# Hybrid block: gated linear attention, latent attention and squared-ReLU feed-forward layer

A Trainium2 kernel in Tile, and a series of changes to it. Each change is traced through the code, then its result is given.

The kernel takes 512 tokens of width 1024 through a layer norm, gated linear attention and latent softmax attention, a gated merge, and a squared-ReLU feed-forward part with two more layer norms. Weights stream through `pump`: DMAs fill `wraw`, ScalarE and VectorE split each block into a high and a low F32R part, and TensorE sums three products per block in PSUM. Generators such as `gla_levels`, `gla_out` and `mla_head` are advanced by `tick` between the matmul groups, which fixes the order in which the code writes its tiles. Tiles come from tagged pools: tags `A` (24 slots) and `C` (8) for large tiles, `B` (22) for scratch, and `mm` and `px` with four PSUM slots each. Dependencies tracked per tile order the engines, and a slot passes to its next tile only when all accesses of the former one are done.

## The inputs

The reference program's inputs, by name, type and shape:

~~~text
x: float32 [1, 512, 1024]
positions: int32 [1, 512]
ln_in_g: float32 [1024]
ln_in_b: float32 [1024]
w_in: float32 [1, 1024, 5840]
w_gla_a2: float32 [1, 16, 512]
b_gla_a2: float32 [1, 512]
gla_norm_g: float32 [1, 1024]
w_o_gla: float32 [1, 1024, 1024]
q_a_norm_g: float32 [1, 384]
w_q_b: float32 [1, 384, 1536]
kv_a_norm_g: float32 [1, 256]
w_kv_b: float32 [1, 256, 2048]
w_o_mla: float32 [1, 1024, 1024]
b_gate: float32 [1, 2048]
w_out: float32 [1, 1024, 1024]
ln1_g: float32 [1, 1024]
ln1_b: float32 [1, 1024]
w_ff1: float32 [1, 1024, 4096]
w_ff2: float32 [1, 4096, 1024]
ln2_g: float32 [1, 1024]
ln2_b: float32 [1, 1024]
~~~

## The kernel

This version passes the check below.

~~~python
import math
from contextlib import ExitStack
import numpy as np
import concourse.bass as bass
import concourse.tile as tile
from concourse import mybir
from concourse._compat import with_exitstack
F32 = mybir.dt.float32
F32R = mybir.dt.float32r
BF = mybir.dt.bfloat16
I32 = mybir.dt.int32
U8 = mybir.dt.uint8
AF = mybir.ActivationFunctionType
ALU = mybir.AluOpType
AX = mybir.AxisListType
P = 128
T = 512
D = 1024
NT = T // P
NK = D // P
LN_EPS = 1e-5
RMS_EPS = 1e-6
GH = 4
HV = 256
MH = 8
QR = 384
KVR = 256
NOPE = 128
ROPE = 64
HQ = NOPE + ROPE
DFF = 4 * D
ALPHA = 2.0 ** 0.25
C_Q, C_K, C_V, C_R, C_A, C_G = 0, 512, 1024, 2048, 3072, 3792
LAT = 720
LQ = 16
LKV = 400
LKR = 656
MAGIC = 12582912.0
TWO_PI_1 = 6.28125
TWO_PI_2 = 0.0019350051879882812
TWO_PI_3 = 2.0 * math.pi - TWO_PI_1 - TWO_PI_2
PI_F = float(np.nextafter(np.float32(math.pi), np.float32(0.0)))
LEVELS = (1, 2, 4, 8, 16, 32, 64)
PACK_A = P + 2 * NK
PACK_B = 3 + 2 + NK + GH + 2 * NK + 2 * NK + P + 32
@with_exitstack
def tile_hybrid_block(ctx: ExitStack, tc: tile.TileContext, I, out, dbg=None):
    nc = tc.nc
    dbg = dbg or {}
    consts = ctx.enter_context(tc.tile_pool(name="consts", bufs=1))
    wp = ctx.enter_context(tc.tile_pool(name="wp", bufs=3))
    pa = ctx.enter_context(tc.tile_pool(name="pa", bufs=32))
    pb = ctx.enter_context(tc.tile_pool(name="pb", bufs=22))
    sm = ctx.enter_context(tc.tile_pool(name="sm", bufs=4))
    pm = ctx.enter_context(tc.tile_pool(name="pm", bufs=4, space=bass.MemoryType.PSUM))
    px = ctx.enter_context(tc.tile_pool(name="px", bufs=4, space=bass.MemoryType.PSUM))
    uid = [0]
    def nm(s):
        uid[0] += 1
        return f"{s}_{uid[0]}"
    TAG_C = ('h0', 'qn', 'PT1', 'res', 'bc', 'hid1')
    def A(shape, dt=F32, n="a"):
        return pa.tile(shape, dt, tag="C" if n in TAG_C else "A", bufs=8 if n in TAG_C else 24, name=nm(n))
    def B(shape, dt=F32, n="b"):
        return pb.tile(shape, dt, tag="B", name=nm(n))
    def S(shape, dt=F32, n="s"):
        return sm.tile(shape, dt, tag=n, name=nm(n))
    def MM(n="mm"):
        return pm.tile([P, T], F32, tag="mm", name=nm(n))
    def PX(shape=(P, T), dt=F32, n="px"):
        return px.tile(list(shape), dt, tag="px", name=nm(n))
    def f(ap):
        return ap.bitcast(F32)
    act = nc.scalar.activation
    vtt = nc.vector.tensor_tensor
    vts = nc.vector.tensor_scalar
    stt = nc.vector.scalar_tensor_tensor
    gtt = nc.gpsimd.tensor_tensor
    mm = nc.tensor.matmul
    def bcast_row(name):
        t = A([P, D], F32, "bc")
        src = I[name]
        nc.scalar.dma_start(t, bass.AP(tensor=src.tensor, offset=src.offset, ap=[[0, P], [1, D]]))
        return t
    def split(src, hi, lo, scale=None):
        if scale is None:
            act(hi, src, AF.Copy)
            return vtt(lo, src, f(hi), op=ALU.subtract)
        else:
            act(hi, src, AF.Copy, scale=scale)
            return stt(lo, src, scale, f(hi), op0=ALU.mult, op1=ALU.subtract)
    ca = consts.tile([P, PACK_A], F32, name="ca")
    nc.scalar.dma_start(ca, I["c_pack_a"])
    xt = []
    def load_x(*tts):
        for tt in tts:
            t = A([P, D], F32, "x")
            for c in (slice(0, T), slice(T, D)) if tt == 0 else (slice(0, D),):
                nc.sync.dma_start(t[:, c], I["x"][tt * P:(tt + 1) * P, c])
            xt.append(t)
    load_x(0, 1)
    ident = ca[:, 0:P]
    g_in = ca[:, P:P + NK]
    b_in = ca[:, P + NK:P + 2 * NK]
    mhalf = consts.tile([P, 8], F32, name="mhalf")
    nc.vector.memset(mhalf, -0.5)
    identr = consts.tile([P, P], F32R, name="identr")
    identb = consts.tile([P, P], BF, name="identb")
    negb = consts.tile([P, P], BF, name="negb")
    stream = []
    st = {"dma": 0, "spl": 0}
    DMA_AHEAD, SPLIT_AHEAD = 2, 1
    def plan(name, c0, n, k_lo=0, k_hi=None, heads=None, res=False):
        w = I[name]
        K = w.shape[0] // P
        k_hi = K if k_hi is None else k_hi
        idx = []
        for k0 in range(k_lo, k_hi, 2):
            nk = min(2, k_hi - k0)
            if heads is None:
                src = w.rearrange("(k p) n -> p k n", p=P)
                dmas = [(slice(0, nk), src[:, k0:k0 + nk, c0:c0 + n], None)]
            else:
                hw, h0, nh = heads
                src = w.rearrange("(k p) (h c) -> p k h c", p=P, c=hw)
                cw = n // nh
                dmas = [(kk, src[:, k0 + kk, h0:h0 + nh, c0:c0 + cw], cw) for kk in range(nk)]
            idx.append(len(stream))
            stream.append({"dmas": dmas, "nk": nk, "n": n, "res": res})
        return {"idx": idx, "nk": k_hi - k_lo}
    def pump(i):
        while st["dma"] < min(len(stream), i + 1 + DMA_AHEAD):
            e = stream[st["dma"]]
            raw = wp.tile([P, 2, T], F32, tag="wraw", name=nm("wraw"))
            for sl, src, cw in e["dmas"]:
                dst = raw[:, sl, :e["n"]]
                if cw is not None:
                    dst = dst.rearrange("p (h c) -> p h c", c=cw)
                nc.sync.dma_start(dst, src)
            e["raw"] = raw
            st["dma"] += 1
        while st["spl"] < min(len(stream), i + 2 + SPLIT_AHEAD):
            e = stream[st["spl"]]
            if st["spl"] > i + SPLIT_AHEAD and not e["res"]:
                break
            nk, n = e["nk"], e["n"]
            if e["res"]:
                hi, lo = A([P, 2, T], F32R, "whr"), A([P, 2, T], F32R, "wlr")
            else:
                hi = wp.tile([P, 2, T], F32R, tag="whi", bufs=2, name=nm("whi"))
                lo = wp.tile([P, 2, T], F32R, tag="wlo", bufs=2, name=nm("wlo"))
            raw = e.pop("raw")
            st["ins"] = act(hi[:, :nk, :n], raw[:, :nk, :n], AF.Copy)
            vtt(lo[:, :nk, :n], raw[:, :nk, :n], f(hi[:, :nk, :n]), op=ALU.subtract)
            e["w"] = (hi, lo)
            st["spl"] += 1
    def weights(pl, k):
        i = pl["idx"][k // 2]
        pump(i)
        hi, lo = stream[i]["w"]
        return hi[:, k % 2, :], lo[:, k % 2, :]
    active = []
    def spawn(g):
        active.append(g)
        return g
    def step(g):
        try:
            next(g)
        except StopIteration:
            active.remove(g)
    WID = [2]
    def tick(width):
        for g in list(active[:width or WID[0]]):
            step(g)
    def finish(*gs):
        while any(g in active for g in gs):
            for g in list(active):
                if g in gs:
                    step(g)
    def gemm_fm(pl, xs, n, evac, width=None, toks=slice(0, T), accs=None):
        na = n // P
        accs = accs or [MM() for _ in range(na)]
        for k in range(pl["nk"]):
            hi, lo = weights(pl, k)
            xh, xl = xs[k][:, 0, toks], xs[k][:, 1, toks]
            first, last = k == 0, k == pl["nk"] - 1
            for a in range(na):
                c = slice(a * P, (a + 1) * P)
                o = accs[a][:, toks]
                mm(o, hi[:, c], xh, start=first, stop=False)
                mm(o, hi[:, c], xl, start=False, stop=False)
                mm(o, lo[:, c], xh, start=False, stop=last)
            if not last:
                tick(width)
        if evac is not None:
            for a in range(na):
                evac(a, accs[a])
                if a == na // 2 - 1:
                    pump(pl["idx"][-1] + 1)
        tick(width)
        return accs
    def gemm_tm(pls, xs, n, evac, width=None, tts=range(NT), guard=None):
        accs = {}
        share = n <= 256 and len(pls) == 1 and len(tts) == NT
        nk = pls[0]["nk"]
        for k in range(nk):
            ws = [weights(pl, k) for pl in pls]
            first, last = k == 0, k == nk - 1
            for tt in tts:
                c = slice(tt * P, (tt + 1) * P)
                xh, xl = xs[k][:, 0, c], xs[k][:, 1, c]
                for j, (hi, lo) in enumerate(ws):
                    if first:
                        if share and tt % 2:
                            accs[tt, j] = accs[tt - 1, j][:, 256:]
                        else:
                            accs[tt, j] = MM()
                    o = accs[tt, j][:, :n]
                    opens = first and not (share and tt % 2)
                    mm(o, xh, hi[:, :n], start=opens, stop=False, skip_group_check=share)
                    mm(o, xh, lo[:, :n], start=False, stop=False, skip_group_check=share)
                    mm(o, xl, hi[:, :n], start=False, stop=last, skip_group_check=share)
            if not last:
                tick(width)
        if guard:
            guard()
        todo = [(tt, j) for tt in tts for j in range(len(pls))]
        for i, (tt, j) in enumerate(todo):
            evac(tt, j, accs[tt, j])
            if i == len(todo) // 2 - 1:
                pump(pls[-1]["idx"][-1] + 1)
        tick(width)
    half = LAT // 2
    PL = {}
    for i in range(2):
        PL["lat", i] = plan("w_in", C_A + i * half, half, res=True)
    PL["q"] = plan("w_in", C_Q, T)
    PL["k"] = plan("w_in", C_K, T)
    for hp in range(2):
        PL["v", hp] = plan("w_in", C_V + hp * T, T)
        PL["r", hp] = plan("w_in", C_R + hp * T, T)
    def plan_qr(g):
        PL["qr", g] = plan("w_q_b", NOPE, 4 * ROPE, heads=(HQ, 4 * g, 4))
    for br in range(2):
        for mb in range(2):
            PL["g", br, mb] = plan("w_in", C_G + br * D + mb * T, T)
        plan_qr(br)
    def plan_pair(pr):
        PL["qn", pr] = plan("w_q_b", 0, 2 * P, heads=(HQ, 2 * pr, 2))
        PL["kn", pr] = plan("w_kv_b", 0, 2 * P, heads=(2 * P, 2 * pr, 2))
        PL["mv", pr] = plan("w_kv_b", P, 2 * P, heads=(2 * P, 2 * pr, 2))
    PL["yg", 0] = plan("w_o_gla", 0, T)
    plan_pair(0)
    PL["yg", 1] = plan("w_o_gla", T, T)
    plan_pair(1)
    plan_pair(2)
    plan_pair(3)
    for mb in range(2):
        PL["ym", mb] = plan("w_o_mla", mb * T, T)
    def plan_zip(key, specs):
        pls = [{"idx": [], "nk": 8} for _ in specs]
        for k0 in range(0, 8, 2):
            for j, (name, c0, kb, res) in enumerate(specs):
                pls[j]["idx"] += plan(name, c0, T, kb + k0, kb + k0 + 2, res=res)["idx"]
        PL[key] = pls
    plan_zip("out", [("w_out", 0, 0, True), ("w_out", T, 0, True)])
    FC = (12, 12, 8)
    fb = 0
    for ci, nb in enumerate(FC):
        for b in range(nb // 4):
            PL["f1", ci, b] = plan("w_ff1", (fb + 4 * b) * P, T, res=(ci == 0 and b == 0))
        if ci < 2:
            for nh in range(2):
                PL["f2", ci, nh] = plan("w_ff2", nh * T, T, fb, fb + nb)
        else:
            plan_zip("f2last", [("w_ff2", 0, fb, True), ("w_ff2", T, fb, True)])
        fb += nb
    def ln_rows(src, dst, mv, on_act=False):
        bst = S([P, 2, 6], F32, "bst")
        for j in range(2):
            nc.vector.bn_stats(bst[:, j, :], src[:, j * T:(j + 1) * T])
        nc.vector.bn_aggr(mv, bst)
        vts(mv[:, 1:2], mv[:, 1:2], LN_EPS, None, op0=ALU.add)
        gtt(mv[:, 1:2], mv[:, 1:2], mhalf[:, 0:1], op=ALU.pow)
        if on_act:
            nmr = S([P, 1], F32, "nmr")
            stt(nmr, mv[:, 0:1], -1.0, mv[:, 1:2], op0=ALU.mult, op1=ALU.mult)
            act(dst, src, AF.Identity, scale=mv[:, 1:2], bias=nmr)
        else:
            vts(dst, src, mv[:, 0:1], mv[:, 1:2], op0=ALU.subtract, op1=ALU.mult)
    def ln_transpose(rows, g, b, outs, hf, alt=False, n="h0"):
        tk = slice(hf * 256, (hf + 1) * 256)
        for k in range(NK):
            if len(outs) <= k:
                outs.append(A([P, 2, T], F32R, n))
            p = MM() if alt and k in (4, 5) else PX()
            for i in range(2):
                nc.tensor.transpose(p[:, i * P:(i + 1) * P], rows[2 * hf + i][:, k * P:(k + 1) * P], ident)
            tmp = B([P, 256], F32, "lnt")
            act(outs[k][:, 0, tk], p[:, :256], AF.Identity, scale=g[:, k:k + 1], bias=b[:, k:k + 1])
            if alt and k % 2:
                act(tmp, p[:, :256], AF.Identity, scale=g[:, k:k + 1], bias=b[:, k:k + 1])
            else:
                vts(tmp, p[:, :256], g[:, k:k + 1], b[:, k:k + 1], op0=ALU.mult, op1=ALU.add)
            yield vtt(outs[k][:, 1, tk], tmp, f(outs[k][:, 0, tk]), op=ALU.subtract)
    mvin = consts.tile([P, NT, 2], F32, name="mvin")
    hT = []
    def ln_in0():
        for tt in range(2):
            ln_rows(xt[tt], xt[tt], mvin[:, tt, :], on_act=tt == 0)
        yield from ln_transpose(xt, g_in, b_in, hT, 0, alt=True)
    pump(-1)
    last_in = list(ln_in0())[6]
    act(identr, ident, AF.Copy)
    act(identb, ident, AF.Copy)
    cb = consts.tile([P, PACK_B], F32, name="cb")
    nc.scalar.dma_start(cb, I["c_pack_b"])
    cut = np.cumsum([0, 3, 2, NK, GH, 2 * NK, NK, NK, P, 32]).tolist()
    qag, kvg, glg, bga, bgt, ln1g, ln1b, neg, invf = [cb[:, cut[i]:cut[i + 1]] for i in range(9)]
    posi = consts.tile([P, NT], I32, name="posi")
    nc.scalar.dma_start(posi, I["positions"].rearrange("(t p) -> p t", p=P))
    lmask = consts.tile([P, len(LEVELS), 64], U8, name="lmask")
    lmi = B([P, len(LEVELS), 64], I32, "lmi")
    nc.scalar.dma_start(lmi, I["c_lmask"])
    wa2 = B([80, T], F32, "wa2")
    nc.gpsimd.memset(wa2, 0.0)
    for i in range(3):
        nc.scalar.dma_start(wa2[32 * i:32 * i + 16, :], I["w_gla_a2"])
    hbg = consts.tile([P, 2 * NK], F32, name="hbg")
    cs2 = consts.tile([P, NT, ROPE], F32, name="cs2")
    sn2 = consts.tile([P, NT, ROPE], F32, name="sn2")
    def prep():
        with tc.issue_after(last_in.ins):
            vts(hbg, bgt, 0.5, None, op0=ALU.mult)
            nc.vector.tensor_copy(negb, neg)
            nc.vector.tensor_copy(lmask, lmi)
        posf = consts.tile([P, NT], F32, name="posf")
        with tc.issue_after(last_in.ins):
            nc.vector.tensor_copy(posf, posi)
        ang = B([P, NT, 32], F32, "ang")
        for tt in range(NT):
            vts(ang[:, tt, :], invf, posf[:, tt:tt + 1], None, op0=ALU.mult)
        yield
        angs = []
        for sh in (0.0, 0.25):
            kq = B([P, NT, 32], F32, "kq")
            vts(kq, ang, 1.0 / (2.0 * math.pi), sh, op0=ALU.mult, op1=ALU.add)
            vts(kq, kq, MAGIC, None, op0=ALU.add)
            vts(kq, kq, MAGIC, None, op0=ALU.subtract)
            r = B([P, NT, 32], F32, "rr")
            stt(r, kq, -TWO_PI_1, ang, op0=ALU.mult, op1=ALU.add)
            stt(r, kq, -TWO_PI_2, r, op0=ALU.mult, op1=ALU.add)
            stt(r, kq, -TWO_PI_3, r, op0=ALU.mult, op1=ALU.add)
            vts(r, r, sh * 2.0 * math.pi, PI_F, op0=ALU.add, op1=ALU.min)
            vts(r, r, -PI_F, None, op0=ALU.max)
            angs.append(r)
            yield
        act(sn2[:, :, 32:], angs[0], AF.Sin)
        act(cs2[:, :, :32], angs[1], AF.Sin)
        nc.vector.tensor_copy(cs2[:, :, 32:], cs2[:, :, :32])
        vts(sn2[:, :, :32], sn2[:, :, 32:], -1.0, None, op0=ALU.mult)
        yield
    def rope(src, cs, sn, dst, tmp, tmp2):
        vtt(tmp, src, cs, op=ALU.mult)
        vtt(tmp2[..., 0:32], src[..., 32:64], sn[..., 0:32], op=ALU.mult)
        vtt(tmp2[..., 32:64], src[..., 0:32], sn[..., 32:64], op=ALU.mult)
        gtt(dst, tmp, tmp2, op=ALU.add)
    lat = [None] * NT
    def ev_lat(i):
        def e(a, j, ps):
            if lat[a] is None:
                lat[a] = A([P, LAT], F32, "lat")
            if (a + i) % 2 == 0:
                nc.vector.tensor_copy(lat[a][:, i * half:(i + 1) * half], ps[:, :half])
            else:
                act(lat[a][:, i * half:(i + 1) * half], ps[:, :half], AF.Copy)
        return e
    QK = [None] * GH
    def ev_q(a, ps):
        QK[a] = A([P, 2, T], F32, "qk")
        act(QK[a][:, 1, :], ps, AF.Copy, scale=P ** -0.5)
    def ev_k(a, ps):
        nc.vector.tensor_copy(QK[a][:, 0, :], ps)
    qlT, ckT, GL, KKs = [], [], [], []
    aT = B([80, T], F32R, "aT")
    wa = B([80, T], F32R, "wa")
    def rms_T(c0, n, g, outs):
        ss = S([P, NT], F32, "ss")
        for tt in range(NT):
            j = B([P, T], F32, "sqj")
            with tc.issue_after(st["ins"].ins):
                act(j[:, :n], lat[tt][:, c0:c0 + n], AF.Square, accum_out=ss[:, tt:tt + 1])
        vts(ss, ss, 1.0 / n, RMS_EPS, op0=ALU.mult, op1=ALU.add)
        rs = S([P, NT], F32, "rs")
        gtt(rs, ss, mhalf[:, :NT], op=ALU.pow)
        yield
        for tt in range(NT):
            vts(lat[tt][:, c0:c0 + n], lat[tt][:, c0:c0 + n], rs[:, tt:tt + 1], None, op0=ALU.mult)
        yield
        for k in range(n // P):
            p = PX()
            for tt in range(NT):
                nc.tensor.transpose(p[:, tt * P:(tt + 1) * P], lat[tt][:, c0 + k * P:c0 + (k + 1) * P], ident)
            yield
            o = A([P, 2, T], F32R, "latT")
            split(p, o[:, 0, :], o[:, 1, :], scale=g[:, k:k + 1])
            outs.append(o)
    t_ln = [None]
    def latents():
        p = PX()
        for tt in range(NT):
            nc.tensor.transpose(p[:16, tt * P:(tt + 1) * P], lat[tt][:, 0:16], ident)
        act(wa, wa2, AF.Copy)
        vtt(wa[64:80], wa2[64:80], f(wa[64:80]), op=ALU.subtract)
        act(aT, wa2, AF.Copy, scale=0.0)
        yield
        for i in (0, 2):
            act(aT[32 * i:32 * i + 16], p[:16, :], AF.Copy)
        at = B([16, T], F32, "at")
        vtt(at, p[:16, :], f(aT[0:16]), op=ALU.subtract)
        nc.vector.tensor_copy(aT[32:48], at)
        yield
        azs = []
        for h in range(GH):
            z = PX()
            mm(z, wa[:, h * P:(h + 1) * P], aT, start=True, stop=True)
            az = B([P, T], F32, "az")
            last = act(az, z, AF.Abs, bias=bga[:, h:h + 1])
            g = B([P, T], F32, "g")
            vts(g, z, bga[:, h:h + 1], 0.0, op0=ALU.add, op1=ALU.min)
            azs.append(az)
            GL.append(g)
            if h % 2 == 1:
                yield
        with tc.issue_after(last.ins):
            for h in range(GH):
                last = act(azs[h], azs[h], AF.Exp, scale=-1.0)
        yield
        with tc.issue_after(last.ins):
            for h in range(GH):
                last = act(azs[h], azs[h], AF.Ln, bias=1.0)
        t_ln[0] = last
        for h in range(GH):
            gtt(GL[h], GL[h], azs[h], op=ALU.subtract)
        yield
    def latents2():
        yield from rms_T(LQ, QR, qag, qlT)
        yield from rms_T(LKV, KVR, kvg, ckT)
        kr = B([P, NT, ROPE], F32, "kr")
        kt1 = B([P, NT, ROPE], F32, "kt1")
        kt2 = B([P, NT, ROPE], F32, "kt2")
        for tt in range(NT):
            rope(lat[tt][:, LKR:LKR + ROPE], cs2[:, tt, :], sn2[:, tt, :], kr[:, tt, :], kt1[:, tt, :], kt2[:, tt, :])
        yield
        krh = B([P, NT, 2, ROPE], F32R, "krh")
        krl = B([P, NT, ROPE], F32R, "krl")
        for i in range(2):
            act(krh[:, :, i, :], kr, AF.Copy)
        vtt(krl, kr, f(krh[:, :, 0, :]), op=ALU.subtract)
        yield
        KK = A([P, 2, T], F32R, "KK")
        p = PX(dt=F32R)
        for tt in range(NT):
            nc.tensor.transpose(p[:, tt * P:(tt + 1) * P], krh[:, tt].rearrange("p a b -> p (a b)"), identr)
        act(KK[:, 0, :], f(p), AF.Copy)
        p = PX(dt=F32R)
        for tt in range(NT):
            nc.tensor.transpose(p[:ROPE, tt * P:(tt + 1) * P], krl[:, tt, :], identr)
        yield
        act(KK[:ROPE, 1, :], f(p[:ROPE]), AF.Copy)
        KKs.append(KK)
    def lr(t2, s):
        v = t2[:, 0, :]
        return bass.AP(tensor=v.tensor, offset=v.offset, ap=[v.ap[0], [2 * s, T // (2 * s)], [T + s, 2], [1, s]])
    def pairs(v, s):
        return v.rearrange("p (n two s) -> p n two s", two=2, s=s)
    Vh = [None] * GH
    Rg = [None] * GH
    ogT = [None] * NK
    def proj_v(hp, guard=None):
        hs = (2 * hp, 2 * hp + 1)
        def e(a, j, ps):
            for i, h in enumerate(hs):
                if Vh[h] is None:
                    Vh[h] = (A([P, NT, HV], F32R, "vh"), A([P, NT, HV], F32R, "vl"))
                split(ps[:, i * HV:(i + 1) * HV], Vh[h][0][:, a, :], Vh[h][1][:, a, :])
        gemm_tm([PL["v", hp]], hT, T, e, guard=guard)
    def proj_r(hp):
        hs = (2 * hp, 2 * hp + 1)
        def e(a, j, ps):
            th = B([P, T], F32, "th")
            act(th, ps, AF.Tanh, scale=0.5)
            for i, h in enumerate(hs):
                if Rg[h] is None:
                    Rg[h] = A([P, NT, HV], F32, "rg")
                stt(Rg[h][:, a, :], th[:, i * HV:(i + 1) * HV], 1.0, ps[:, i * HV:(i + 1) * HV],
                    op0=ALU.add, op1=ALU.mult)
        gemm_tm([PL["r", hp]], hT, T, e)
    SS = [None] * GH
    def rows(s):
        return P - s if s >= 32 else P
    def gla_levels(h):
        qk = QK[h]
        QK[h] = None
        rp = A([P, 2, T], F32, "rp")
        nc.vector.tensor_copy(rp[:, 1, :], GL[h])
        nc.gpsimd.memset(rp[:, 0, :], 0.0)
        SD = B([P, NT, P], F32, "SD")
        p = PX()
        for tt in range(NT):
            c = slice(tt * P, (tt + 1) * P)
            mm(p[:, c], qk[:, 0, c], qk[:, 1, c], start=True, stop=True)
        yield
        vtt(SD, p.rearrange("p (t i) -> p t i", i=P), ident[:, None, :].to_broadcast([P, NT, P]), op=ALU.mult)
        SDf = SD.rearrange("p t i -> p (t i)")
        s128 = s256 = None
        def vec(s):
            E = B([P, T], F32, "E")
            act(pairs(E, s), lr(rp, s), AF.Exp, scale=1.0 / 16.0)
            M = B([P, T], F32, "M")
            vtt(pairs(M, s), pairs(E, s), lr(qk, s), op=ALU.mult)
            if s < 256:
                Rv, Pv = pairs(rp[:, 0, :], s), pairs(rp[:, 1, :], s)
                n = T // (2 * s)
                gtt(Rv[:, :, 0, :], Rv[:, :, 0, :], Pv[:, :, 1, s - 1:s].to_broadcast([P, n, s]), op=ALU.add)
                gtt(Pv[:, :, 1, :], Pv[:, :, 1, :], Pv[:, :, 0, s - 1:s].to_broadcast([P, n, s]), op=ALU.add)
            return M
        def take(s, p):
            nonlocal s128, s256
            if s <= 64:
                n, m = 64 // s, rows(s)
                mk = lmask[:m, LEVELS.index(s), :].rearrange("p (n s) -> p n s", s=s)
                nc.vector.copy_predicated(
                    SDf[:m].rearrange("p (t n two s) -> p t n two s", t=NT, two=2, s=s)[:, :, :, 1, :],
                    mk[:, None].to_broadcast([m, NT, n, s]),
                    p[:m, :256].rearrange("p (t n s) -> p t n s", t=NT, s=s))
            elif s == 128:
                s128 = B([P, 2, 2, P], F32R, "s128")
                split(p[:, :256].rearrange("p (a b) -> p a b", b=P), s128[:, 0], s128[:, 1])
            else:
                s256 = A([P, 2, 2, 2 * P], F32R, "s256")
                split(p.rearrange("p (a b) -> p a b", b=256), s256[:, 0], s256[:, 1])
        s = 1
        M = vec(1)
        yield
        prev = None
        while s < T:
            p = PX()
            if s <= 64:
                for tt in range(NT):
                    c = slice(tt * P, (tt + 1) * P)
                    mm(p[:rows(s), tt * 64:(tt + 1) * 64].rearrange("p (n s) -> p n s", s=s),
                       M[:, tt * P:tt * P + rows(s)], pairs(M[:, c], s)[:, :, 1, :], start=True, stop=True)
            elif s == 128:
                for i in range(2):
                    mm(p[:, i * P:(i + 1) * P], M[:, 2 * i * P:(2 * i + 1) * P],
                       M[:, (2 * i + 1) * P:(2 * i + 2) * P], start=True, stop=True)
            else:
                for j in range(2):
                    mm(p[:, j * 256:(j + 1) * 256], M[:, j * P:(j + 1) * P], M[:, 256:], start=True, stop=True)
            if prev is not None:
                take(*prev)
            prev = (s, p)
            s *= 2
            if s < T:
                M = vec(s)
            yield
        sd = A([P, 2, NT, P], F32R, "sd")
        act(sd[:, 0], SD, AF.Copy)
        gtt(sd[:, 1], SD, f(sd[:, 0]), op=ALU.subtract)
        take(*prev)
        SS[h] = (sd, s128, s256)
        yield
    def gla_out(h):
        while SS[h] is None or Vh[h] is None or Rg[h] is None:
            yield
        sd, s128, s256 = SS[h]
        def blk(j, i, w):
            if i == j:
                return sd[:, w, i, :]
            if j // 2 == i // 2:
                return s128[:, w, j // 2, :]
            return s256[:, w, j, (i - 2) * P:(i - 1) * P]
        vh, vl = Vh[h]
        ss = S([P, NT], F32, "gss")
        ps = []
        for i in range(NT):
            if i % 2 == 0:
                ps.append(PX())
            o = ps[i // 2][:, (i % 2) * HV:(i % 2 + 1) * HV]
            for j in range(i + 1):
                mm(o, blk(j, i, 0), vh[:, j, :], start=j == 0, stop=False)
                mm(o, blk(j, i, 0), vl[:, j, :], start=False, stop=False)
                mm(o, blk(j, i, 1), vh[:, j, :], start=False, stop=j == i)
            sq = B([P, HV], F32, "osq")
            act(sq, o, AF.Square, accum_out=ss[:, i:i + 1])
            if i >= 1:
                yield
        vts(ss, ss, 4.0 / HV, 4.0 * RMS_EPS, op0=ALU.mult, op1=ALU.add)
        rs = S([P, NT], F32, "grs")
        gtt(rs, ss, mhalf[:, :NT], op=ALU.pow)
        yield
        og = [B([P, 2, HV], F32, "og") for _ in range(2)]
        for i in range(NT):
            o = ps[i // 2][:, (i % 2) * HV:(i % 2 + 1) * HV]
            stt(og[i // 2][:, i % 2, :], o, rs[:, i:i + 1], Rg[h][:, i, :], op0=ALU.mult, op1=ALU.mult)
        yield
        for kk in range(2):
            k = 2 * h + kk
            p = PX()
            for tt in range(NT):
                nc.tensor.transpose(p[:, tt * P:(tt + 1) * P], og[tt // 2][:, tt % 2, kk * P:(kk + 1) * P], ident)
            yield
            o = A([P, 2, T], F32R, "ogT")
            split(p, o[:, 0, :], o[:, 1, :], scale=glg[:, k:k + 1])
            ogT[k] = o
    omT = [None] * MH
    STAG = 3
    QS = [None] * MH
    scale = HQ ** -0.5
    def mla_qr(g):
        qst = []
        def ev_qr(a, j, ps):
            src = ps[:, :4 * ROPE].rearrange("p (h c) -> p h c", c=ROPE)
            csb = cs2[:, a, None, :].to_broadcast([P, 4, ROPE])
            snb = sn2[:, a, None, :].to_broadcast([P, 4, ROPE])
            t1 = B([P, 4, ROPE], F32, "rt1")
            t2 = B([P, 4, ROPE], F32, "rt2")
            rope(src, csb, snb, t1, t1, t2)
            q2 = B([P, 4, 2, ROPE], F32R, "q2")
            split(t1, q2[:, :, 0, :], q2[:, :, 1, :], scale=scale)
            qst.append(q2)
        gemm_tm([PL["qr", g]], qlT, 4 * ROPE, ev_qr)
        def tr():
            for h in range(4):
                p = PX(dt=F32R)
                for tt in range(NT):
                    nc.tensor.transpose(p[:, tt * P:(tt + 1) * P], qst[tt][:, h].rearrange("p a b -> p (a b)"), identr)
                yield
                q = B([P, T], F32R, "QS")
                act(q, f(p), AF.Copy)
                QS[4 * g + h] = q
        return spawn(tr())
    def mla_pair(pr):
        vt = [None] * NT
        qn = [None] * 2
        kn = [None] * 2
        def ev_v(a, j, ps):
            t = B([P, 2, 256], F32R, "mv")
            split(ps[:, :256], t[:, 0, :], t[:, 1, :])
            vt[a] = t
        def ev_n(dst, sc):
            def e(a, ps):
                dst[a] = A([P, 2, T], F32R, "qn")
                split(ps, dst[a][:, 0, :], dst[a][:, 1, :], scale=sc)
            return e
        gemm_fm(PL["qn", pr], qlT, 256, ev_n(qn, scale))
        gemm_fm(PL["kn", pr], ckT, 256, ev_n(kn, None))
        return ([spawn(mla_head(2 * pr + a, a, qn[a], kn[a], vt)) for a in range(2)],
                lambda guard=None: gemm_tm([PL["mv", pr]], ckT, 256, ev_v, guard=guard))
    def mla_head(h, hl, qn, kn, vt):
        for _ in range((0 if h == MH - 1 else STAG) * hl):
            yield
        KK, qs = KKs[0], QS[h]
        Ps = []
        P02 = B([P, T], F32, "P02")
        for i in range(NT):
            n = P * (i + 1)
            nn = max(n, 2 * P)
            c = slice(i * P, (i + 1) * P)
            p = PX()
            o = p[:, :nn]
            mm(o, qn[:, 0, c], kn[:, 0, :nn], start=True, stop=False)
            mm(o, qn[:, 0, c], kn[:, 1, :nn], start=False, stop=False)
            mm(o, qn[:, 1, c], kn[:, 0, :nn], start=False, stop=False)
            mm(o, qs[:, c], KK[:, 0, :nn], start=False, stop=False)
            mm(o, qs[:ROPE, c], KK[:ROPE, 1, :nn], start=False, stop=False)
            mm(p[:, c], identb, negb, start=False, stop=True)
            mx = S([P, 1], F32, "mx")
            nc.vector.tensor_reduce(mx, p[:, :n], axis=AX.X, op=ALU.max, negate=True)
            Pm = P02[:, :P] if i == 0 else P02[:, P:] if i == 2 else B([P, T], F32, "Pm")
            sme = S([P, 1], F32, "sme")
            act(Pm[:, :n], p[:, :n], AF.Exp, bias=mx, accum_out=sme)
            nc.vector.reciprocal(sme, sme)
            vts(Pm[:, :n], Pm[:, :n], sme, None, op0=ALU.mult)
            Ps.append(Pm)
            if i != 0:
                yield
        PT = [A([P, 2, T], F32R, "PT0"), A([P, 2, T], F32R, "PT1"), B([P, 2, 256], F32R, "PT2")]
        plan_t = ([(i, 0, i) for i in range(4)], [(i - 1, 1, i) for i in range(1, 4)] + [(3, 3, 3)],
                  [(i - 2, 2, i) for i in range(2, 4)])
        for b, (pl, pt) in enumerate(zip(plan_t, PT)):
            n = len(pl) * P
            p = PX()
            for cc, j, i in pl:
                nc.tensor.transpose(p[:, cc * P:(cc + 1) * P], Ps[i][:, j * P:(j + 1) * P], ident)
            split(p[:, :n], pt[:, 0, :], pt[:, 1, :])
            if b != 1:
                yield
        PT0, PT1, PT2 = PT
        while vt[NT - 1] is None:
            yield
        o = PX()
        for j in range(NT):
            c = slice(hl * P, (hl + 1) * P)
            vh, vl = vt[j][:, 0, c], vt[j][:, 1, c]
            if j == 0:
                ph, pl, od = PT0[:, 0, :], PT0[:, 1, :], o
            elif j == 1:
                ph, pl, od = PT1[:, 0, :384], PT1[:, 1, :384], o[:, 128:]
            elif j == 2:
                ph, pl, od = PT2[:, 0, :], PT2[:, 1, :], o[:, 256:]
            else:
                ph, pl, od = PT1[:, 0, 384:], PT1[:, 1, 384:], o[:, 384:]
            mm(od, vh, ph, start=j == 0, stop=False)
            mm(od, vh, pl, start=False, stop=False)
            mm(od, vl, ph, start=False, stop=j == NT - 1)
        yield
        om = A([P, 2, T], F32R, "omT")
        st["om"] = split(o, om[:, 0, :], om[:, 1, :])
        omT[h] = om
    def ln_in1():
        for i in range(4):
            if i == 0:
                load_x(2)
            if i == 2:
                load_x(3)
            yield
        with tc.issue_after(last_in.ins):
            for tt in (2, 3):
                ln_rows(xt[tt], xt[tt], mvin[:, tt, :])
        yield
        yield from ln_transpose(xt, g_in, b_in, hT, 1, alt=False)
    t_ln1 = spawn(ln_in1())
    t_prep = None
    for hf in range(2):
        if hf == 1:
            finish(t_ln1)
            t_prep = spawn(prep())
        for i in range(2):
            gemm_tm([PL["lat", i]], hT, half, ev_lat(i), tts=(2 * hf, 2 * hf + 1))
    t_lat = spawn(latents())
    gemm_fm(PL["q"], hT, T, ev_q)
    t_lat2 = spawn(latents2())
    gemm_fm(PL["k"], hT, T, ev_k)
    finish(t_prep, t_lat)
    lv = [False] * GH
    def lane_levels():
        for h in range(GH):
            yield from gla_levels(h)
            lv[h] = True
    def lane_out():
        for h in range(GH):
            yield from gla_out(h)
    t_lv, t_out = spawn(lane_levels()), spawn(lane_out())
    def levels_upto(h):
        while not lv[h]:
            step(t_lv)
    WID[0] = 3
    proj_v(0)
    proj_r(0)
    finish(t_lat2)
    proj_v(1, lambda: levels_upto(1))
    proj_r(1)
    t_gla = [t_lv, t_out]
    gt = [None] * NK
    for br in range(2):
        for mb in range(2):
            def ev_g(a, ps):
                m = mb * 4 + a
                if gt[m] is None:
                    gt[m] = A([P, 2, T], F32, "gt")
                act(gt[m][:, br, :], ps, AF.Tanh, scale=0.5, bias=hbg[:, br * NK + m:br * NK + m + 1])
            gemm_fm(PL["g", br, mb], hT, T, ev_g)
        mla_qr(br)
    hT = None
    def y_gla(mb):
        def ev_y(a, ps):
            g = gt[mb * 4 + a]
            stt(g[:, 0, :], g[:, 0, :], 1.0, ps, op0=ALU.add, op1=ALU.mult)
        gemm_fm(PL["yg", mb], ogT, T, ev_y)
    mT = []
    def y_mla(mb):
        def ev_y2(a, ps):
            g = gt[mb * 4 + a]
            stt(g[:, 1, :], g[:, 1, :], 1.0, ps, op0=ALU.add, op1=ALU.mult)
            vtt(g[:, 0, :], g[:, 0, :], g[:, 1, :], op=ALU.add)
            m = A([P, 2, T], F32R, "mT")
            st["om"] = split(g[:, 0, :], m[:, 0, :], m[:, 1, :], scale=0.5)
            mT.append(m)
        gemm_fm(PL["ym", mb], omT_lazy, T, ev_y2)
    class Lazy:
        def __getitem__(self, h):
            while omT[h] is None:
                tick(2)
            return omT[h]
    omT_lazy = Lazy()
    finish(*t_gla)
    WID[0] = 2
    y_gla(0)
    WID[0] = 4
    t0, mv = mla_pair(0)
    mv()
    y_gla(1)
    t1, mv = mla_pair(1)
    mv(lambda: finish(*t0))
    t2, mv = mla_pair(2)
    mv(lambda: finish(*t1))
    t3, mv = mla_pair(3)
    mv(lambda: finish(*t2))
    y_mla(0)
    res = []
    def residual():
        bg, bb = bcast_row("ln_in_g"), bcast_row("ln_in_b")
        for tt in range(NT):
            t = A([P, D], F32, "res")
            nc.sync.dma_start(t, I["x"][tt * P:(tt + 1) * P, :])
            res.append(t)
        yield
        with tc.issue_after(st["om"].ins):
            vts(bg, bg, ALPHA, None, op0=ALU.mult)
            vts(bb, bb, ALPHA, None, op0=ALU.mult)
        for tt in range(NT):
            t = res[tt]
            vts(t, t, mvin[:, tt, 0:1], mvin[:, tt, 1:2], op0=ALU.subtract, op1=ALU.mult)
            gtt(t, t, bg, op=ALU.mult)
            gtt(t, t, bb, op=ALU.add)
            yield
    t_res = spawn(residual())
    y_mla(1)
    finish(t_res)
    def ev_res(a, j, ps):
        vtt(res[a][:, j * T:(j + 1) * T], ps, res[a][:, j * T:(j + 1) * T], op=ALU.add)
    h1T = []
    def ln1(hf):
        for tt in (2 * hf, 2 * hf + 1):
            mv = S([P, 2], F32, "mv")
            ln_rows(res[tt], res[tt], mv)
            yield
        for k, _ in enumerate(ln_transpose(res, ln1g, ln1b, h1T, hf, n="h1")):
            if k % 2:
                yield
    gemm_tm(PL["out"], mT, T, ev_res, tts=(0, 1))
    t_ln = spawn(ln1(0))
    gemm_tm(PL["out"], mT, T, ev_res, tts=(2, 3))
    finish(t_ln)
    t_ln = spawn(ln1(1))
    accs = gemm_fm(PL["f1", 0, 0], h1T, T, None, toks=slice(0, 256))
    finish(t_ln)
    def residual1():
        bg, bb = bcast_row("ln1_g"), bcast_row("ln1_b")
        yield
        vts(bg, bg, ALPHA, None, op0=ALU.mult)
        vts(bb, bb, ALPHA, None, op0=ALU.mult)
        for tt in range(NT):
            gtt(res[tt], res[tt], bg, op=ALU.mult)
            gtt(res[tt], res[tt], bb, op=ALU.add)
            yield
    def ln2(tt, bst=None):
        mv = S([P, 2], F32, "mv")
        r = res[tt]
        if bst is None:
            bst = S([P, 2, 6], F32, "bst")
            for j in range(2):
                nc.vector.bn_stats(bst[:, j, :], r[:, j * T:(j + 1) * T])
        nc.vector.bn_aggr(mv, bst)
        vts(mv[:, 1:2], mv[:, 1:2], LN_EPS, None, op0=ALU.add)
        gtt(mv[:, 1:2], mv[:, 1:2], mhalf[:, 0:1], op=ALU.pow)
        for j in range(2):
            c = slice(j * T, (j + 1) * T)
            stt(r[:, c], r[:, c], mv[:, 0:1], bg[:, c], op0=ALU.subtract, op1=ALU.mult)
            stt(r[:, c], r[:, c], mv[:, 1:2], bb[:, c], op0=ALU.mult, op1=ALU.add)
            nc.sync.dma_start(out[tt * P:(tt + 1) * P, c], r[:, c])
        yield
    for ci, nb in enumerate(FC):
        hid = []
        def ev_h(a, ps):
            hh = A([P, 2, T], F32R, "hid0" if len(hid) < 8 else "hid1")
            r = B([P, T], F32, "relu")
            act(r, ps, AF.Relu)
            act(hh[:, 0, :], r, AF.Square)
            gtt(r, r, r, op=ALU.mult)
            vtt(hh[:, 1, :], r, f(hh[:, 0, :]), op=ALU.subtract)
            hid.append(hh)
        for b in range(nb // 4):
            if ci == 0 and b == 0:
                gemm_fm(PL["f1", ci, b], h1T, T, ev_h, toks=slice(256, T), accs=accs)
                spawn(residual1())
            else:
                gemm_fm(PL["f1", ci, b], h1T, T, ev_h)
        if ci < 2:
            for nh in range(2):
                gemm_tm([PL["f2", ci, nh]], hid, T, lambda a, j, ps: ev_res(a, nh, ps))
        else:
            bg, bb = bcast_row("ln2_g"), bcast_row("ln2_b")
            gemm_tm(PL["f2last"], hid, T, ev_res, tts=(0, 1))
            spawn(ln2(0))
            spawn(ln2(1))
            gemm_tm(PL["f2last"], hid, T, ev_res, tts=(2,))
            spawn(ln2(2))
            tt, r, bst = 3, res[3], S([P, 4, 6], F32, "bst4")
            for c0, n in ((0, T), (T, 256), (T + 256, 256)):
                acc = MM()[:, :n]
                ws = slice(c0 % T, c0 % T + n)
                for k in range(nb):
                    hi, lo = weights(PL["f2last"][c0 // T], k)
                    xh, xl = hid[k][:, 0, tt * P:], hid[k][:, 1, tt * P:]
                    mm(acc, xh, hi[:, ws], start=k == 0, stop=False)
                    mm(acc, xh, lo[:, ws], start=False, stop=False)
                    mm(acc, xl, hi[:, ws], start=False, stop=k == nb - 1)
                    tick(None)
                vtt(r[:, c0:c0 + n], acc, r[:, c0:c0 + n], op=ALU.add)
                for j in range(c0 // 256, (c0 + n) // 256):
                    nc.vector.bn_stats(bst[:, j, :], r[:, j * 256:(j + 1) * 256])
            finish(spawn(ln2(3, bst)))
_FLAT = {
    'x': (T, D), 'positions': (T,), 'ln_in_g': (D,), 'ln_in_b': (D,), 'w_in': (D, 5840), 'w_gla_a2': (16, 512),
    'w_o_gla': (D, D), 'w_q_b': (QR, MH * HQ), 'w_kv_b': (KVR, MH * 256), 'w_o_mla': (D, D), 'w_out': (D, D),
    'ln1_g': (D,), 'ln1_b': (D,), 'w_ff1': (D, DFF), 'w_ff2': (DFF, D), 'ln2_g': (D,), 'ln2_b': (D,),
}
def _host(inputs):
    arrays = {n: np.ascontiguousarray(np.asarray(inputs[n]).reshape(s)) for n, s in _FLAT.items()}
    def cols(name):
        return np.asarray(inputs[name]).reshape(-1, P).T
    e = np.arange(0, ROPE, 2, dtype=np.float32) / np.float32(ROPE)
    invf = (np.float32(1.0) / np.power(np.float32(10000.0), e)).astype(np.float32)
    i = np.arange(P)
    neg = np.where(i[:, None] >= i[None, :], 0.0, -1e30).astype(np.float32)
    lm = np.zeros((P, len(LEVELS), 64), np.int32)
    for li, s in enumerate(LEVELS):
        right = i.reshape(-1, 2, s)[:, 1, :].reshape(-1)
        lm[:, li] = (i[:, None] // (2 * s) == right[None, :] // (2 * s)) & ((i[:, None] // s) % 2 == 0)
    arrays['c_lmask'] = lm
    arrays['c_pack_a'] = np.ascontiguousarray(np.concatenate(
        [np.eye(P, dtype=np.float32), cols('ln_in_g'), cols('ln_in_b')], axis=1))
    arrays['c_pack_b'] = np.ascontiguousarray(np.concatenate(
        [cols(n) for n in ('q_a_norm_g', 'kv_a_norm_g', 'gla_norm_g', 'b_gla_a2', 'b_gate', 'ln1_g', 'ln1_b')]
        + [neg, np.broadcast_to(invf, (P, 32))], axis=1))
    return arrays
def kernel(**inputs):
    import concourse.bacc as _bacc
    import concourse.tile as _tile
    from concourse.bass_utils import run_bass_kernel_spmd as _run
    nc = _bacc.Bacc("TRN2", target_bir_lowering=False, num_devices=1)
    arrays, aps = {}, {}
    for name, a in _host(inputs).items():
        arrays[f"in_{name}_dram"] = a
        aps[name] = nc.dram_tensor(f"in_{name}_dram", a.shape, mybir.dt.from_np(a.dtype), kind="ExternalInput").ap()
    o = nc.dram_tensor("out_0_dram", (T, D), F32, kind="ExternalOutput").ap()
    with _tile.TileContext(nc, schedule_with_timeline_sim=True) as tc:
        tile_hybrid_block(tc, aps, o)
    r = _run(nc, [arrays], core_ids=[0])
    return r.results[0]["out_0_dram"].reshape(1, T, D)
~~~

## The check

Each version is built for the chip and then run in the instruction-level simulator with its race detector on. The run must end, and the outputs must be finite and agree with the reference within bounds. A version can fail by a data race (a PSUM bank conflict among them), a semaphore race, a deadlock, NaN or inf, wrong values, a read of memory that it has not written, or a refusal by the build. The simulator fills memory that was never written with NaN and refuses most reads of bytes that still belong to an earlier tile. Tile gives a tile its slot at its first write; tiles of one tag take their slots in the order in which the code first writes them, while other ready work may be reordered; a deadlock over slots is found when the kernel is built.

## Change 1, to the kernel above

~~~diff
--- before.py
+++ after.py
@@ -528,12 +528,12 @@
         def take(s, p):
             nonlocal s128, s256
             if s <= 64:
-                n, m = 64 // s, rows(s)
-                mk = lmask[:m, LEVELS.index(s), :].rearrange("p (n s) -> p n s", s=s)
+                n = 64 // s
+                mk = lmask[:, LEVELS.index(s), :].rearrange("p (n s) -> p n s", s=s)
                 nc.vector.copy_predicated(
-                    SDf[:m].rearrange("p (t n two s) -> p t n two s", t=NT, two=2, s=s)[:, :, :, 1, :],
-                    mk[:, None].to_broadcast([m, NT, n, s]),
-                    p[:m, :256].rearrange("p (t n s) -> p t n s", t=NT, s=s))
+                    SDf.rearrange("p (t n two s) -> p t n two s", t=NT, two=2, s=s)[:, :, :, 1, :],
+                    mk[:, None].to_broadcast([P, NT, n, s]),
+                    p[:, :256].rearrange("p (t n s) -> p t n s", t=NT, s=s))
             elif s == 128:
                 s128 = B([P, 2, 2, P], F32R, "s128")
                 split(p[:, :256].rearrange("p (a b) -> p a b", b=P), s128[:, 0], s128[:, 1])
~~~

The change drops the row limit `m` in `take`, so `copy_predicated` covers all 128 partitions of `SDf`, `lmask` and `p` at each level up to 64, while the matmuls keep `rows(s)`. Two things are to be checked: whether every partition of `p` that `copy_predicated` reads has been written at levels 32 and 64, and whether `lmask` is zero for all rows from `rows(s)` upward.

`rows(s)` gives 96 at level 32 and 64 at level 64. The matmuls write `p[:rows(s), tt * 64:(tt + 1) * 64]` for four `tt`, so of the 256 columns only partitions 0 to 95, then 0 to 63, are written. Each `p` is a new `PX()` in one of four slots that earlier tiles have used. The new `copy_predicated` has `p[:, :256]` as its source. At level 32 that takes in partitions 96 to 127, which this tile never wrote and whose bytes still belong to the slot's earlier tile.

`lm` asks `(i // s) % 2 == 0` of a row. Rows 96 to 127 give i // 32 = 3, and rows 64 to 127 give i // 64 = 1. Both are odd, so the mask is zero there and nothing stale enters `SD`. The source operand spans those rows all the same.

Levels 1 to 16 write all 128 rows, so head 0's `take` at level 32 is the first refused read. A chip would discard the masked rows; only the simulator's rule is broken.

Verdict: it reads memory that it has not written, or goes out of bounds.

Result: the version read memory that it had not written, or went out of bounds.

~~~text
RuntimeError: Attempt to read data for psum tensor px_222_1207 (id: 55) accessed memory that's potentially conflicting with
  - px_197_1072 (line 71, id: 51)
~~~

## Change 2, to the kernel above

~~~diff
--- before.py
+++ after.py
@@ -506,24 +506,20 @@
         nc.vector.tensor_copy(rp[:, 1, :], GL[h])
         nc.gpsimd.memset(rp[:, 0, :], 0.0)
         SD = B([P, NT, P], F32, "SD")
-        p = PX()
-        for tt in range(NT):
-            c = slice(tt * P, (tt + 1) * P)
-            mm(p[:, c], qk[:, 0, c], qk[:, 1, c], start=True, stop=True)
-        yield
-        vtt(SD, p.rearrange("p (t i) -> p t i", i=P), ident[:, None, :].to_broadcast([P, NT, P]), op=ALU.mult)
         SDf = SD.rearrange("p t i -> p (t i)")
         s128 = s256 = None
+        def advance(s):
+            Rv, Pv = pairs(rp[:, 0, :], s), pairs(rp[:, 1, :], s)
+            n = T // (2 * s)
+            gtt(Rv[:, :, 0, :], Rv[:, :, 0, :], Pv[:, :, 1, s - 1:s].to_broadcast([P, n, s]), op=ALU.add)
+            gtt(Pv[:, :, 1, :], Pv[:, :, 1, :], Pv[:, :, 0, s - 1:s].to_broadcast([P, n, s]), op=ALU.add)
         def vec(s):
             E = B([P, T], F32, "E")
             act(pairs(E, s), lr(rp, s), AF.Exp, scale=1.0 / 16.0)
             M = B([P, T], F32, "M")
             vtt(pairs(M, s), pairs(E, s), lr(qk, s), op=ALU.mult)
             if s < 256:
-                Rv, Pv = pairs(rp[:, 0, :], s), pairs(rp[:, 1, :], s)
-                n = T // (2 * s)
-                gtt(Rv[:, :, 0, :], Rv[:, :, 0, :], Pv[:, :, 1, s - 1:s].to_broadcast([P, n, s]), op=ALU.add)
-                gtt(Pv[:, :, 1, :], Pv[:, :, 1, :], Pv[:, :, 0, s - 1:s].to_broadcast([P, n, s]), op=ALU.add)
+                advance(s)
             return M
         def take(s, p):
             nonlocal s128, s256
~~~

The change removes the matmuls and the masked multiply that filled `SD` at the start of `gla_levels`, with one `yield`, and moves the running-sum update of `rp` into `advance`. Two things are to be checked: whether every element of `SD` that the copy into `sd` reads has been written with its score, and whether `advance` updates `rp` only after `vec` has read it for that level.

`SD` is now written only by the `copy_predicated` in `take`, at levels 1 to 64. Its destination is the `[:, :, :, 1, :]` half of each pair, that is the columns whose index has the bit of s set, and there only the rows that `lmask` admits. Column 0 of each 128-column block has no bit set, so it is no level's destination. A diagonal element has one index for row and column, while the mask wants an even row block and an odd column block, so it is never selected. `act(sd[:, 0], SD, AF.Copy)` reads all four blocks whole, and column 0 there is still bytes of the tile that held this slot of tag `B` before.

In `vec`, the `act` that reads `lr(rp, s)` stands before `advance(s)`, and the tracked dependency keeps the write to `rp` behind that read. Inside `advance` the two `gtt` keep their order. This place holds.

The read of `SD` is what breaks, and on a chip the diagonal scores would be leftover data.

Verdict: it reads memory that it has not written, or goes out of bounds.

Result: the version read memory that it had not written, or went out of bounds.

~~~text
RuntimeError: Attempt to read data for sbuf tensor SD_178_967 (id: 150) accessed memory that's potentially conflicting with
  - az_121_661 (line 65, id: 106)
~~~

## Change 3, to the kernel above

~~~diff
--- before.py
+++ after.py
@@ -58,9 +58,9 @@
     def nm(s):
         uid[0] += 1
         return f"{s}_{uid[0]}"
-    TAG_C = ('h0', 'qn', 'PT1', 'res', 'bc', 'hid1')
+    TAG_C = ('x', 'PT0', 'PT1', 'res')
     def A(shape, dt=F32, n="a"):
-        return pa.tile(shape, dt, tag="C" if n in TAG_C else "A", bufs=8 if n in TAG_C else 24, name=nm(n))
+        return pa.tile(shape, dt, tag="C" if n in TAG_C else "A", bufs=5 if n in TAG_C else 27, name=nm(n))
     def B(shape, dt=F32, n="b"):
         return pb.tile(shape, dt, tag="B", name=nm(n))
     def S(shape, dt=F32, n="s"):
@@ -497,8 +497,6 @@
                     op0=ALU.add, op1=ALU.mult)
         gemm_tm([PL["r", hp]], hT, T, e)
     SS = [None] * GH
-    def rows(s):
-        return P - s if s >= 32 else P
     def gla_levels(h):
         qk = QK[h]
         QK[h] = None
@@ -528,12 +526,12 @@
         def take(s, p):
             nonlocal s128, s256
             if s <= 64:
-                n, m = 64 // s, rows(s)
-                mk = lmask[:m, LEVELS.index(s), :].rearrange("p (n s) -> p n s", s=s)
+                n = 64 // s
+                mk = lmask[:, LEVELS.index(s), :].rearrange("p (n s) -> p n s", s=s)
                 nc.vector.copy_predicated(
-                    SDf[:m].rearrange("p (t n two s) -> p t n two s", t=NT, two=2, s=s)[:, :, :, 1, :],
-                    mk[:, None].to_broadcast([m, NT, n, s]),
-                    p[:m, :256].rearrange("p (t n s) -> p t n s", t=NT, s=s))
+                    SDf.rearrange("p (t n two s) -> p t n two s", t=NT, two=2, s=s)[:, :, :, 1, :],
+                    mk[:, None].to_broadcast([P, NT, n, s]),
+                    p[:, :256].rearrange("p (t n s) -> p t n s", t=NT, s=s))
             elif s == 128:
                 s128 = B([P, 2, 2, P], F32R, "s128")
                 split(p[:, :256].rearrange("p (a b) -> p a b", b=P), s128[:, 0], s128[:, 1])
@@ -549,8 +547,8 @@
             if s <= 64:
                 for tt in range(NT):
                     c = slice(tt * P, (tt + 1) * P)
-                    mm(p[:rows(s), tt * 64:(tt + 1) * 64].rearrange("p (n s) -> p n s", s=s),
-                       M[:, tt * P:tt * P + rows(s)], pairs(M[:, c], s)[:, :, 1, :], start=True, stop=True)
+                    mm(p[:, tt * 64:(tt + 1) * 64].rearrange("p (n s) -> p n s", s=s), M[:, c],
+                       pairs(M[:, c], s)[:, :, 1, :], start=True, stop=True)
             elif s == 128:
                 for i in range(2):
                     mm(p[:, i * P:(i + 1) * P], M[:, 2 * i * P:(2 * i + 1) * P],
@@ -659,7 +657,7 @@
         return ([spawn(mla_head(2 * pr + a, a, qn[a], kn[a], vt)) for a in range(2)],
                 lambda guard=None: gemm_tm([PL["mv", pr]], ckT, 256, ev_v, guard=guard))
     def mla_head(h, hl, qn, kn, vt):
-        for _ in range((0 if h == MH - 1 else STAG) * hl):
+        for _ in range(STAG * hl):
             yield
         KK, qs = KKs[0], QS[h]
         Ps = []
@@ -717,7 +715,7 @@
             mm(od, vl, ph, start=False, stop=j == NT - 1)
         yield
         om = A([P, 2, T], F32R, "omT")
-        st["om"] = split(o, om[:, 0, :], om[:, 1, :])
+        split(o, om[:, 0, :], om[:, 1, :])
         omT[h] = om
     def ln_in1():
         for i in range(4):
@@ -786,7 +784,7 @@
             stt(g[:, 1, :], g[:, 1, :], 1.0, ps, op0=ALU.add, op1=ALU.mult)
             vtt(g[:, 0, :], g[:, 0, :], g[:, 1, :], op=ALU.add)
             m = A([P, 2, T], F32R, "mT")
-            st["om"] = split(g[:, 0, :], m[:, 0, :], m[:, 1, :], scale=0.5)
+            split(g[:, 0, :], m[:, 0, :], m[:, 1, :], scale=0.5)
             mT.append(m)
         gemm_fm(PL["ym", mb], omT_lazy, T, ev_y2)
     class Lazy:
@@ -817,9 +815,8 @@
             nc.sync.dma_start(t, I["x"][tt * P:(tt + 1) * P, :])
             res.append(t)
         yield
-        with tc.issue_after(st["om"].ins):
-            vts(bg, bg, ALPHA, None, op0=ALU.mult)
-            vts(bb, bb, ALPHA, None, op0=ALU.mult)
+        vts(bg, bg, ALPHA, None, op0=ALU.mult)
+        vts(bb, bb, ALPHA, None, op0=ALU.mult)
         for tt in range(NT):
             t = res[tt]
             vts(t, t, mvin[:, tt, 0:1], mvin[:, tt, 1:2], op0=ALU.subtract, op1=ALU.mult)
~~~

The change regroups the `A` tiles into five slots of tag `C` and 27 of tag `A`, runs the level matmuls and `take` at full height, and drops a head's stagger exception and an `issue_after`. Two things are to be checked: whether five `C` slots serve `x`, `PT0`, `PT1` and `res` in first-write order, and whether 27 `A` slots serve all other tiles without a circular wait.

When the gate loop starts, `x` is the only name of tag `C` that has been written: four tiles for five slots. `PT0` and `PT1` come from `mla_head` and `res` from `residual`, all coded after that loop, so `C` makes nothing wait there.

A head of `lane_levels` takes 12 steps and writes `sd` in the twelfth. The projections and their guard give 34 steps and the first gate block eight, so head 3's `sd`, step 48, comes at the sixth tick of `PL["g", 0, 1]`. Tag `A` then holds eight `h0`, five `latT`, `KK`, six `ogT`, head 3's `vh`, `vl` and `rg`, and four `gt`: 27 of 27.

Head 3's three tiles are freed by `gla_out(3)`, which reads that `sd`. `h0` is freed by the `br` 1 gate blocks, which need `mm` slots. All four hold the sums of `PL["g", 0, 1]`, which leave into `gt` tiles that follow `sd` in tag `A`. The rest is last read after the loop, so the circle is closed.

Verdict: it deadlocks.

Result: the version deadlocked.

~~~text
DeadlockException: Deadlock detected!
Tile sd_468_2449 (needed by I-2450, InstActivation from kernel.py::567) is waiting for a slot of tag 'A' of pool 'pa' (bufs=27); all of that tag's slots are held by KK_194_1060, gt_431_2273, gt_432_2275, gt_436_2283, gt_437_2285, h0_12_117, h0_15_125, h0_18_133, h0_21_141, h0_24_149, h0_27_157, h0_30_165, h0_33_173, latT_150_830, latT_155_856, latT_157_876, latT_175_956, latT_180_985, ogT_307_1643, ogT_314_1675, ogT_368_1952, ogT_376_1990, ogT_441_2299, ogT_450_2335, rg_379_2009, vh_322_1709, vl_323_1710.
Tile mm_487_2540 (needed by I-2541, InstMatmult from kernel.py::220) is waiting for a slot of tag 'mm' of pool 'pm' (bufs=4); all of that tag's slots are held by mm_443_2307, mm_444_2308, mm_445_2309, mm_446_2310.
[cut]
~~~

## Change 4, to the kernel above

~~~diff
--- before.py
+++ after.py
@@ -506,24 +506,20 @@
         nc.vector.tensor_copy(rp[:, 1, :], GL[h])
         nc.gpsimd.memset(rp[:, 0, :], 0.0)
         SD = B([P, NT, P], F32, "SD")
-        p = PX()
-        for tt in range(NT):
-            c = slice(tt * P, (tt + 1) * P)
-            mm(p[:, c], qk[:, 0, c], qk[:, 1, c], start=True, stop=True)
-        yield
-        vtt(SD, p.rearrange("p (t i) -> p t i", i=P), ident[:, None, :].to_broadcast([P, NT, P]), op=ALU.mult)
         SDf = SD.rearrange("p t i -> p (t i)")
         s128 = s256 = None
+        def advance(s):
+            Rv, Pv = pairs(rp[:, 0, :], s), pairs(rp[:, 1, :], s)
+            n = T // (2 * s)
+            gtt(Rv[:, :, 0, :], Rv[:, :, 0, :], Pv[:, :, 1, s - 1:s].to_broadcast([P, n, s]), op=ALU.add)
+            gtt(Pv[:, :, 1, :], Pv[:, :, 1, :], Pv[:, :, 0, s - 1:s].to_broadcast([P, n, s]), op=ALU.add)
         def vec(s):
             E = B([P, T], F32, "E")
             act(pairs(E, s), lr(rp, s), AF.Exp, scale=1.0 / 16.0)
             M = B([P, T], F32, "M")
             vtt(pairs(M, s), pairs(E, s), lr(qk, s), op=ALU.mult)
             if s < 256:
-                Rv, Pv = pairs(rp[:, 0, :], s), pairs(rp[:, 1, :], s)
-                n = T // (2 * s)
-                gtt(Rv[:, :, 0, :], Rv[:, :, 0, :], Pv[:, :, 1, s - 1:s].to_broadcast([P, n, s]), op=ALU.add)
-                gtt(Pv[:, :, 1, :], Pv[:, :, 1, :], Pv[:, :, 0, s - 1:s].to_broadcast([P, n, s]), op=ALU.add)
+                advance(s)
             return M
         def take(s, p):
             nonlocal s128, s256
@@ -540,9 +536,32 @@
             else:
                 s256 = A([P, 2, 2, 2 * P], F32R, "s256")
                 split(p.rearrange("p (a b) -> p a b", b=256), s256[:, 0], s256[:, 1])
-        s = 1
-        M = vec(1)
-        yield
+        q1 = B([P, NT, 64], F32, "q1")
+        act(q1, pairs(rp[:, 1, :], 1)[:, :, 1, :], AF.Exp, scale=1.0 / 16.0)
+        xs = [B([P, 2, 192], F32, "x1") for _ in range(2)]
+        for i in range(2):
+            t2 = slice(2 * i * P, 2 * (i + 1) * P)
+            act(xs[i][:, :, :P], qk[:, 1, t2].rearrange("p (t i) -> p t i", i=P), AF.Copy)
+            vtt(xs[i][:, :, P:], q1[:, 2 * i:2 * i + 2, :],
+                qk[:, 1, t2].rearrange("p (t n two) -> p t n two", t=2, two=2)[:, :, :, 1], op=ALU.mult)
+        advance(1)
+        yield
+        px1 = []
+        for i in range(2):
+            p = PX()
+            for t in range(2):
+                c = slice((2 * i + t) * P, (2 * i + t + 1) * P)
+                mm(p[:, t * 192:(t + 1) * 192], qk[:, 0, c], xs[i][:, t, :], start=True, stop=True)
+            px1.append(p)
+        s = 2
+        M = vec(2)
+        yield
+        for i, p in enumerate(px1):
+            pt = p[:, :384].rearrange("p (t c) -> p t c", c=192)
+            d = SD[:, 2 * i:2 * i + 2, :]
+            vtt(d, pt[:, :, :P], ident[:, None, :].to_broadcast([P, 2, P]), op=ALU.mult)
+            nc.vector.copy_predicated(d.rearrange("p t (n two) -> p t n two", two=2)[:, :, :, 1],
+                                      lmask[:, 0, None, :].to_broadcast([P, 2, 64]), pt[:, :, P:])
         prev = None
         while s < T:
             p = PX()
~~~

The change computes the diagonal and level-1 scores together, from `q1` and the two `xs` tiles into two `px1` tiles, and fills `SD` from those before the loop starts at level 2. Two things are to be checked: whether `xs` and the slices of `px1` give `SD` the scores that the separate steps gave, and whether holding both `px1` tiles across a `yield` leaves tag `px` enough slots.

The left operand is `qk[:, 0, c]`, and `xs[i][:, t, :]` holds 128 copied query columns, then 64 odd queries times `q1`, the exponential of `rp[:, 1]` at odd tokens. The separate level 1 scaled even keys by the exponential of `rp[:, 0]`, which the `memset` made 0, so by 1. Mask 0 admits only even rows, so the admitted scores agree. `q1` reads `rp` before `advance(1)` writes it. Two 192-column products fill 384 of 512 columns on all 128 rows; the second `start=True` clears status bits and not data, as the Trainium skill states on its PSUM page. The `ident` product on the two `d` slices writes all four blocks of `SD`, each before its masked copy.

Tag `px` has four slots, and `gla_out` can hold two as `ps` beside the two `px1` tiles. The readers of `px1`, `vtt` and `copy_predicated`, take `ident`, `lmask` and `SD` and need no later `px` tile. Any further `px` tile, `ps[1]` included, can therefore wait for `px1` without a circle. Tag `B` trades level 1's `E` and `M` for `q1` and two `x1` tiles, all last read before the loop.

Verdict: it passes the check.

Result: the version passed the check.

## Change 5, on top of change 4

~~~diff
--- before.py
+++ after.py
@@ -568,8 +568,8 @@
             if s <= 64:
                 for tt in range(NT):
                     c = slice(tt * P, (tt + 1) * P)
-                    mm(p[:rows(s), tt * 64:(tt + 1) * 64].rearrange("p (n s) -> p n s", s=s),
-                       M[:, tt * P:tt * P + rows(s)], pairs(M[:, c], s)[:, :, 1, :], start=True, stop=True)
+                    mm(p[:, tt * 64:(tt + 1) * 64].rearrange("p (n s) -> p n s", s=s), M[:, c],
+                       pairs(M[:, c], s)[:, :, 1, :], start=True, stop=True)
             elif s == 128:
                 for i in range(2):
                     mm(p[:, i * P:(i + 1) * P], M[:, 2 * i * P:(2 * i + 1) * P],
~~~

The change makes the level matmuls up to 64 use all 128 columns of `M[:, c]` and write all partitions of `p`, while `take` keeps its `rows(s)` limit. Two things are to be checked: whether the products written to `p` beyond `rows(s)` stay out of `SD`, and whether all of `M[:, c]` has been written when the matmul reads it at levels 32 and 64.

The left operand of the level matmul is now `M[:, c]`, 128 columns, and its output is `p[:, tt * 64:(tt + 1) * 64]` on 128 partitions. Partition r of `p` comes from column r of that operand alone, so the rows below `rows(s)` hold the same products. `take` reads `p[:m, :256]` and writes `SDf[:m]`, with m 96 at level 32 and 64 at level 64. The added rows, 96 to 127 and 64 to 127, have no reader and stay out of `SD`. The four matmuls use disjoint columns of one bank, each as a complete group; `start=True` clears status bits and not data (the Trainium skill, PSUM page), so earlier columns stand.

`vec(s)` writes `M` through `pairs(M, s)`: eight pairs of 64 columns at level 32, four pairs of 128 at level 64, 512 columns either way. `E` is filled through the same pattern from `lr(rp, s)`. `vec(s)` is called before the matmuls of its level, and their dependency on `M` puts the read behind that write. No column is unwritten.

Verdict: it passes the check.

Result: the version passed the check.
